# A change to a kernel

A Trainium2 kernel in raw Bass. Each change is traced through the code before it is run; then its result is given, and at the end why.

## The inputs

From the reference program:

~~~python
D_MODEL = 1024
BATCH = 1
SEQ = 256
DEPTH = 2
N_MIXERS = 2
N_SB_LAYERS = (DEPTH + 1) // 2
N_MLA_LAYERS = DEPTH // 2
Q_BLOCK = 128
EPS = 1e-6
SB_HEADS = 16
SB_HEAD_DIM = D_MODEL // SB_HEADS
MLA_HEADS = 16
MLA_Q_LORA = 256
MLA_KV_LORA = 128
MLA_NOPE_DIM = 64
MLA_ROPE_DIM = 32
MLA_V_DIM = 64
ROPE_THETA = 10000.0
D_FF = 2816
FFN_RESIDUAL_WEIGHT = 0.5
N_NORMS_PER_LAYER = 6
N_A_LAYERS = DEPTH // 2
N_B_LAYERS = DEPTH - N_A_LAYERS
M_HEADS = 4
M_DV = D_MODEL // M_HEADS
M_DK = M_DV // 2
M_CHUNK = 64
GATE_CAP = 15.0
M_QK_W = M_HEADS * M_DK
M_V_W = M_HEADS * M_DV
M_IN_COLS = 2 * M_QK_W + 2 * M_V_W + 2 * M_HEADS
M_SPLITS = [M_QK_W, 2 * M_QK_W, 2 * M_QK_W + M_V_W, 2 * M_QK_W + 2 * M_V_W, 2 * M_QK_W + 2 * M_V_W + M_HEADS]
A_HEAD_DIM = 64
A_Q_HEADS = D_MODEL // A_HEAD_DIM
A_KV_HEADS = 4
A_GROUP = A_Q_HEADS // A_KV_HEADS
WINDOW = 128
ROPE_DIM = A_HEAD_DIM // 4
ROPE_THETA_2 = 500000.0
D_FF_2 = 4 * D_MODEL
PLE_DIM = 256
LN_EPS = 1e-5
def setup_inputs(seed=0):
    out = dict(first_inputs(seed))
    for name, value in second_inputs(seed + 1).items():
        if name != "x":
            out[name + "_2"] = value
    return out
def setup_inputs(seed=0):
    import zlib
    import numpy as np
    out = dict(_drawn_inputs(seed))
    spreads = {}
    factors = {'a_b_igate_2': 64.0,
     'a_head_norm_g_2': 36.907,
     'kv_b_2': 8.0,
     'b_b_q_2': 50.167,
     'b_sinks_2': 8.0,
     'b_b_o_2': 4.262,
     'ple_b_gate_2': 8.0}
    for name, (base, spread) in spreads.items():
        noise = np.random.default_rng([zlib.crc32(name.encode()), seed]).standard_normal(out[name].shape)
        drawn = base * np.exp(spread * noise) if base else spread * noise
        out[name] = __import__('jax').numpy.asarray(drawn.astype(out[name].dtype))
    for name, factor in factors.items():
        out[name] = (out[name] * factor).astype(out[name].dtype)
    return out
~~~

## The kernel

This version passes the check below. Parts that the changes do not touch are left out, as marked.

~~~python
from contextlib import ExitStack
import numpy as np
import concourse.bass as bass
from concourse import mybir
F32 = mybir.dt.float32
F32R = mybir.dt.float32r
I32 = mybir.dt.int32
ALU = mybir.AluOpType
ACT = mybir.ActivationFunctionType
AX = mybir.AxisListType
P = 128
S = 256
T = S // P
D = 1024
KD = D // P
BANK = 512
RAW = 2
RING = 4
UNIT = 2048
GW = 256
FF = 2816
FG = FF // GW
FF2 = 4096
MG = FF2 // GW
EPS = 1e-6
LN_EPS = 1e-5
HEADS = 16
HD = 64
PAIRS = HEADS // 2
QB = 3 * P
NG = 12 * KD + 3
Q_LORA, KV_LORA, ROPE, NOPE = 256, 128, 32, 64
MLA_IN = Q_LORA + KV_LORA + ROPE
MLA_W = NOPE + ROPE
MLA_COPIES = (1, 4), (4, 16)
KV_HEADS = 4
ROPE2 = 16
M_HEADS = 4
M_DK = 128
M_DV = 256
# ... lines 41 to 47 left out
STAGE_UNITS = {"ffn": 3 * FG, "sb": 16, "mla": 9, "mlstm": 17, "swa": 10, "mlp": 2 * MG, "ple": 5}
# ... lines 49 to 52 left out
        self.eng, self.sem, self.n = eng, sem, 0
    def link(self, ins):
        self.n += 1
        ins.then_inc(self.sem, 1)
        self.eng.wait_ge(self.sem, self.n)
    def count(self, ins):
        self.n += 1
        ins.then_inc(self.sem, 1)
def inverse_frequencies(theta, width):
    return (np.float32(theta) ** (-(np.arange(0, width, 2, dtype=np.float32) / np.float32(width)))).astype(np.float32)
def build(nc, a, out):
    ctx = ExitStack()
    with ctx:
        def sb(name, shape, dt=F32):
            return ctx.enter_context(nc.sbuf_tensor(name, shape, dt))
        def sem(name):
            return ctx.enter_context(nc.semaphore(name))
        x = sb("x_rows", [P, T, D])
        xn = sb("scratch_rows", [P, T, D])
        xTh = sb("turned_high", [P, KD, S], F32R)
        xTl = sb("turned_low", [P, KD, S], F32R)
        raw = sb("weights_raw", [P, RAW, UNIT])
        whi = sb("weights_high", [P, RING, UNIT], F32R)
        wlo = sb("weights_low", [P, RING, UNIT], F32R)
# ... lines 77 to 79 left out
        vec = sb("row_vectors", [P, 3, D])
        gain_rows = sb("gain_rows", [NG, P])
        gain_cols = sb("gain_columns", [P, NG])
        ident = sb("identity", [P, P])
# ... lines 84 to 86 left out
        work = sb("work", [P, 13312])
# ... lines 88 to 91 left out
        causal = sb("causal_bias", [P, QB])
        window = sb("window_bias", [P, QB])
# ... lines 94 to 105 left out
        acc = ctx.enter_context(nc.psum_tensor("acc", [P, T, D], F32))
        wk = ctx.enter_context(nc.psum_tensor("wk", [P, 4, BANK], F32))
# ... lines 108 to 110 left out
        unit_done = sem("unit_done")
        x_loaded = [sem(f"x_loaded_{t}") for t in range(T)]
        result = sem("result_ready")
# ... lines 114 to 125 left out
        mix_turned = sem("mixed_turned")
        mix_high = sem("mixed_turned_high")
# ... lines 128 to 137 left out
        dve_chain = sem("dve_chain")
# ... lines 139 to 150 left out
        mixed = sem("mixed")
# ... lines 152 to 161 left out
        def quarter_units(w):
            return w.rearrange("(h k p) (c n) -> h c p k n", p=P, k=4, n=BANK)
# ... lines 164 to 175 left out
        plan, at = [], 0
# ... lines 177 to 180 left out
        def slot(tensor, u, k):
            return tensor[:, u % tensor.shape[1], :].rearrange("p (k n) -> p k n", k=k)
        NARROW = {}
        for name, U, _ in plan:
# ... lines 185 to 204 left out
        mla_qT = work[0:MLA_W, 3072:7168].rearrange("p (h s) -> p h s", s=S)
        mla_kT = work[0:MLA_W, 7168:11264].rearrange("p (h s) -> p h s", s=S)
        mla_v = work[:, 11264:13312].rearrange("p (t d) -> p t d", t=T)
        swa_q = work[:, 0:2048].rearrange("p (t h w) -> p t h w", t=T, h=HEADS)
        swa_kv = work[:, 2048:3072].rearrange("p (t n) -> p t n", t=T)
        swa_qT = work[0:HD, 3072:7168].rearrange("p (h s) -> p h s", s=S)
        swa_kT = work[0:HD, 7168:8192].rearrange("p (h s) -> p h s", s=S)
# ... lines 212 to 232 left out
        sin2 = trig[:, 32:48].rearrange("p (t n) -> p t n", t=T)
        cos1 = trig[:, 48:80].rearrange("p (t n) -> p t n", t=T)
        cos2 = trig[:, 80:96].rearrange("p (t n) -> p t n", t=T)
        NMAX, SUMS, RECIP, SINKX, SMALL = range(5)
# ... lines 237 to 243 stand in the diff
        ple_rows = work[:, 12800:13312].rearrange("p (t n) -> p t n", t=T)
        def rope(E, order, rows, sin, cos, n, at, tiles=range(T)):
            heads = rows.shape[2]
            shape = [P, T, heads, n]
            size = T * heads * n
            prods = [work[:, at + j * size:at + (j + 1) * size]
                     .rearrange("p (t h n) -> p t h n", t=T, h=heads) for j in range(4)]
            x1, x2 = rows[:, :, :, 0:n], rows[:, :, :, n:2 * n]
            for t in tiles:
                c = cos[:, t, :].unsqueeze(1).broadcast_to([P, heads, n])
                s_ = sin[:, t, :].unsqueeze(1).broadcast_to([P, heads, n])
                for dst, src, by in ((0, x1, c), (1, x2, s_), (2, x2, c), (3, x1, s_)):
                    last = E.tensor_tensor(prods[dst][:, t], src[:, t], by, ALU.mult)
                    if not (t == tiles[-1] and dst == 3):
                        order.count(last)
            order.link(last)
            for t in tiles:
                last = E.tensor_tensor(x1[:, t], prods[0][:, t], prods[1][:, t], ALU.subtract)
                order.count(last)
                last = E.tensor_tensor(x2[:, t], prods[2][:, t], prods[3][:, t], ALU.add)
# ... lines 264 to 269 stand in the diff
        def _(sp):
            def load(u, src, k, n):
                if u >= RAW:
                    sp.wait_ge(unit_ready, u - RAW + 1)
                sp.dma_start(slot(raw, u, k)[:, :, 0:n], src).then_inc(landed[u % RAW], 16)
# ... lines 275 to 283 left out
            def mlp(U, l):
# ... lines 285 to 288 left out
                for r in (MG - 2, MG - 1):
                    load(mlp_down_unit(U, r), mlp_down[l][r], 2, D)
            def quarters(U, w, col=0, halves=2):
                w = quarter_units(w[:, col:col + halves * BANK])
# ... lines 293 to 298 stand in the diff
                    load(U + j, w[j], 8, GW)
            for t in range(T):
                sp.dma_start(x[:, t, :], x_d[:, t, :]).then_inc(x_loaded[t], 16)
            sp.dma_start(gain_rows[0:12 * KD, :], g.rearrange("l n (k p) -> (l n k) p", p=P)).then_inc(gains_loaded, 16)
            sp.dma_start(gain_rows[12 * KD:12 * KD + 2, :],
                         a["mla_q_norm"].rearrange("l (k p) -> (l k) p", p=P)).then_inc(gains_loaded, 16)
            sp.dma_start(gain_rows[12 * KD + 2:NG, :], a["mla_kv_norm"]).then_inc(gains_loaded, 16)
# ... lines 306 to 308 left out
            for s, (name, U, n) in enumerate(plan):
# ... lines 310 to 316 left out
                if name == "mla":
                    w_in, w_uq, w_ukv = a["mla_w_in"][0], a["mla_w_uq"][0], a["mla_w_ukv"][0]
                    for h in range(2):
                        load(U + h, w_in[h * BANK:(h + 1) * BANK, :].rearrange("(k p) n -> p k n", p=P), 4, MLA_IN)
                    w_uq = w_uq.rearrange("(k p) n -> p k n", p=P)
# ... lines 322 to 328 stand in the diff
                    load(U + 4, w_in[:, 3 * D:3 * D + 2 * M_HEADS].rearrange("(k p) n -> p k n", p=P), 8, 2 * M_HEADS)
                    quarters(U + 5, w_in, D)
                    columns(U + 9, w_in, 0, 4)
                    quarters(U + 13, a["a_w_out_2"][0])
# ... lines 333 to 339 stand in the diff
                    sp.dma_start(ple_rows, a["p_2"][n].rearrange("b (t p) n -> p (b t) n", p=P)).then_inc(p_loaded, 16)
                    quarters(U, a["ple_w_gate_2"][n])
                    load(U + 4, row_units(a["ple_w_proj_2"][n])[0], 2, D)
# ... lines 343 to 349 left out
        def _(pool):
# ... lines 351 to 379 left out
                               a[b][0].partition_broadcast(P)).then_inc(ml["bias_loaded"], 16)
# ... lines 381 to 395 stand in the diff
                order.count(nc.gpsimd.memset(ml_bound, 0.0))
                order.link(nc.gpsimd.memset(ml_select, 0.0))
# ... lines 398 to 408 left out
            def swa_stage():
                pool.wait_ge(trig_ready, 1)
                pool.wait_ge(swa_s["rows_kept_v"], 1)
# ... lines 412 to 426 stand in the diff
                    pool.dma_start(vec[:, n % 3, 0:v.shape[0]], v.partition_broadcast(P)).then_inc(vec_loaded[n % 3], 16)
# ... lines 428 to 435 left out
            order = Chain(pool, pool_order)
# ... lines 437 to 450 left out
        def _(pe):
            def wait_unit(u):
                pe.wait_ge(unit_ready, u + 1)
# ... lines 454 to 457 left out
                return nc.tensor.matmul(dst, ll, rh, start=False, stop=last)
# ... lines 459 to 471 stand in the diff
                    dst = wk[:, k // 2, t * S + (k % 2) * P:t * S + (k % 2 + 1) * P]
# ... lines 473 to 548 left out
            def row_tile(u, dst, k0, t, n):
                wh, wl = slot(whi, u, 4), slot(wlo, u, 4)
                r = slice(t * P, (t + 1) * P)
                for k in range(4):
                    wait_turned(k0 + k, t)
                    mm = product(dst, (xTh[:, k0 + k, r], xTl[:, k0 + k, r]), (wh[:, k, 0:n], wl[:, k, 0:n]),
                                 k0 + k == 0, k0 + k == KD - 1)
                return mm
            def row_product(U, dst, halves=2, n=BANK, last=False, turn_second=None):
                for c in range(halves):
                    u = U + 2 * c
                    if c == 0 and turn_second is not None:
                        open_rows(u, lambda j, t: row_tile(u + j, dst(t, 0), 4 * j, t, n), turn_second)
                    elif last and c == halves - 1:
                        for t in range(T):
                            for h in range(2):
                                if t == 0:
                                    wait_unit(u + h)
                                mm = row_tile(u + h, dst(t, c), 4 * h, t, n)
                                if t == T - 1:
                                    mm.then_inc(unit_done, 1)
                            if t == 0:
                                mm.then_inc(result, 1)
                    else:
                        for h in range(2):
                            wait_unit(u + h)
# ... lines 575 to 580 stand in the diff
                    group_down(ffn_units(U, r + 1)[2], r % 2, r == 0)
# ... lines 582 to 614 left out
            def sb_stage(U, turn_second):
# ... lines 616 to 646 left out
                for step in range(HEADS + 5):
# ... lines 648 to 651 left out
                    if 0 <= step - 3 < HEADS:
                        tails(step - 3)
                    if step >= 5:
# ... lines 655 to 667 stand in the diff
                    pe.wait_ge(sm["probs_ready"], h + 1)
                    if h >= 2:
                        pe.wait_ge(sm["probs_kept"], h - 1)
                    for b in range(3):
                        mm = nc.tensor.transpose(wk[:, 2 + h % 2, b * P:(b + 1) * P], hid[:, h % 3, b * P:(b + 1) * P],
                                                 ident[:, :])
# ... lines 674 to 679 stand in the diff
                    nc.tensor.matmul(acc[:, 1, c], p[:, P:S], v(h, 0), start=True, stop=False)
# ... lines 681 to 692 stand in the diff
                    kept = (f - 4) // 2 + 1
                    pe.wait_ge(sm["fill_a" if f % 2 == 0 else "fill_v"], kept)
            def mla_stage(U, turn_second):
# ... lines 696 to 733 left out
                wh, wl = whi[:, u % RING, :], wlo[:, u % RING, :]
                for j in range(PAIRS):
                    f = 2 + j
                    fill_free(mla_s, f)
                    for e in range(2):
                        c = slice((2 * j + e) * P, (2 * j + e + 1) * P)
# ... lines 740 to 761 stand in the diff
                    fill_free(sm, f)
                    for e in range(2):
                        for t in range(T):
                            mm = nc.tensor.transpose(wk[0:width, (f + shift) % 4, e * S + t * P:e * S + (t + 1) * P],
                                                     rows[:, t, 2 * j + e, :], ident[:, :])
                    mm.then_inc(sm["fill_ready"], 1)
            def mlstm_stage(U, turn_second):
# ... lines 769 to 771 left out
                wh, wl = slot(whi, u, 8), slot(wlo, u, 8)
# ... lines 773 to 823 left out
                pe.wait_ge(ml["v_kept"], 1)
                for h in range(M_HEADS):
                    outputs(h)
            def swa_stage(U, turn_second):
                pe.wait_ge(ple_s["times"], 1)
# ... lines 829 to 846 stand in the diff
                wait_unit(u)
                wh, wl = slot(whi, u, 2), slot(wlo, u, 2)
# ... lines 849 to 866 left out
            for s, (name, U, n) in enumerate(plan):
# ... lines 868 to 872 left out
                def between(s=s, m=m):
                    if plan[s + 1][0] == "mlstm":
                        turn(m + 1, x, lambda t: (x_ready, T * (s + 1) - 1 + t), 0)
# ... lines 876 to 890 left out
                if name == "mlstm":
                    mlstm_stage(U, turn_second)
                if name == "swa":
# ... lines 894 to 900 stand in the diff
        @block.scalar
        def _(act):
            chain = Chain(act, act_chain)
            A = nc.scalar.activation
# ... lines 905 to 910 left out
            def split_to(u):
                while next_unit[0] < min(u, TOTAL):
                    split(next_unit[0])
                    next_unit[0] += 1
            def root_mean_square(src, t, at, half=False):
# ... lines 916 to 918 left out
                A(stat[:, at + 2:at + 3], stat[:, at:at + 1], ACT.Sqrt, scale=(4.0 if half else 1.0) / D,
                  bias=eps[:, 1:2] if half else eps[:, 0:1]).then_inc(std_ready, 1)
            def keep_turned(m, gain, t):
                r = slice(t * P, (t + 1) * P)
                for b in range(KD // 2):
                    act.wait_ge(turned, KD * m + 4 * t + b + 1)
                    if gain is None:
                        A(xTh[:, 2 * b:2 * b + 2, r], wk[:, b, t * S:(t + 1) * S].rearrange("p (k s) -> p k s", k=2),
                          ACT.Copy).then_inc(turned_high, 1)
                    else:
                        for k in (2 * b, 2 * b + 1):
# ... lines 930 to 939 stand in the diff
                    root_mean_square(x[:, t, :], t, 4 + t)
# ... lines 941 to 1050 left out
            def pair_high(j):
                act.wait_ge(sbs["out_ready"], 2 * j + 2)
                A(xTh[:, j, :], acc[:, j % 2, 0:S], ACT.Copy).then_inc(sbs["out_high"], 1)
            def keep_fills(sm, fills, first, dst, width, shift=0):
                for f in fills:
                    if f % 2 == 0:
                        act.wait_ge(sm["fill_ready"], f - first + 1)
# ... lines 1058 to 1064 stand in the diff
                        act.wait_ge(sm["out_ready"], h - 1)
                    A(probs_T[:, h % 2, :], wk[:, 2 + h % 2, 0:QB], ACT.Copy).then_inc(sm["probs_kept"], 1)
                act.preload_act_table_set("natural_log_exp_and_others")
                for h in range(HEADS):
                    act.wait_ge(sm["max_ready"], h + 1)
                    for t, c in ((0, slice(0, P)), (1, slice(P, QB))):
                        e, at = hid[:, h % 3, c], 2 * h + t
                        ins = A(e, e, ACT.Exp, bias=att_stat[:, NMAX, at:at + 1], accum_out=att_stat[:, SUMS, at:at + 1])
# ... lines 1073 to 1084 stand in the diff
                        chain.count(A(xn[:, t, at:at + width], acc[:, t, at:at + width], ACT.Square,
                                      accum_out=stat[:, 16 + 2 * t + j:17 + 2 * t + j]))
                    act.wait_ge(act_chain, chain.n)
                    for j, width in enumerate((Q_LORA, KV_LORA)):
                        A(stat[:, 20 + 2 * t + j:21 + 2 * t + j], stat[:, 16 + 2 * t + j:17 + 2 * t + j], ACT.Sqrt,
                          scale=1.0 / width, bias=eps[:, 0:1]).then_inc(mla_s["squares"], 1)
                def keep_c(t):
                    r = slice(t * P, (t + 1) * P)
                    act.wait_ge(mla_s["c_turned"], t + 1)
                    for k, src in enumerate((wk[:, 0, t * P:(t + 1) * P], wk[:, 0, S + t * P:S + (t + 1) * P], wk[:, 1, r])):
                        ins = A(xTh[:, k, r], src, ACT.Copy, scale=gain_cols[:, 96 + k:97 + k])
                        if k:
                            ins.then_inc(mla_s["c_high"], 1)
                squares(0)
                split_to(U + 4)
                keep_c(0)
                squares(1)
                keep_c(1)
                act.wait_ge(mla_s["q_rows"], 1)
# ... lines 1104 to 1112 stand in the diff
                for t in range(T):
                    A(ml_gate[:, t, :], acc[:, t, :], ACT.Sigmoid).then_inc(ml["o_kept"], 1)
                split_to(U + 9)
                act.wait_ge(ml["biased"], 1)
                A(ml_small[:, 0:16], ml_small[:, 0:16], ACT.Tanh, scale=1.0 / GATE_CAP).then_inc(ml["tanh"], 1)
# ... lines 1118 to 1125 left out
                for h in range(M_HEADS):
                    act.wait_ge(ml["bounded"], h + 1)
                    A(ml_decay[:, h, :], ml_decay[:, h, :], ACT.Exp).then_inc(ml["decay_ready"], 1)
                split_to(U + 14)
                for j in range(2):
                    act.wait_ge(unit_done, U + 10 + j)
                    A(ml_q[:, 2 * j:2 * j + 2, :].rearrange("p h s -> p (h s)"), wk[:, 1 + j, :], ACT.Copy,
                      scale=M_DK ** -0.5).then_inc(ml["q_kept"], 1)
                    split_to(U + 15)
# ... lines 1135 to 1145 stand in the diff
            before = None
            for s, (name, U, n) in enumerate(plan + [(None, TOTAL, 0)]):
                scaled = name in ("ffn", "sb", "mla")
# ... lines 1149 to 1167 left out
                    ffn(U, hidden, opened)
                    hidden, opened = hidden + FG, opened + 1
# ... lines 1170 to 1187 stand in the diff
        def _(dve):
            chain = Chain(dve, dve_chain)
# ... lines 1190 to 1194 left out
            def split_to(u):
                while next_unit[0] < min(u, TOTAL):
                    split(next_unit[0])
                    next_unit[0] += 1
            def keep_turned(m, gain, t):
                r = slice(t * P, (t + 1) * P)
                for b in range(KD // 2):
                    dve.wait_ge(turned_high, KD * m + 4 * t + b + 1)
                    if gain is None:
                        V.tensor_tensor(xTl[:, 2 * b:2 * b + 2, r], wk[:, b, t * S:(t + 1) * S].rearrange("p (k s) -> p k s", k=2),
                                        xTh[:, 2 * b:2 * b + 2, r].bitcast(F32), ALU.subtract).then_inc(turned_kept, 1)
                    else:
                        for k in (2 * b, 2 * b + 1):
                            ins = V.scalar_tensor_tensor(xTl[:, k, r], wk[:, b, t * S + (k % 2) * P:t * S + (k % 2 + 1) * P],
# ... lines 1209 to 1218 stand in the diff
            def wait_std():
                stds[0] += 1
# ... lines 1221 to 1350 left out
            def keep_fills(sm, fills, first, dst, width, shift=0):
                for f in fills:
                    if f % 2:
                        dve.wait_ge(sm["fill_ready"], f - first + 1)
# ... lines 1355 to 1361 stand in the diff
                        dve.wait_ge(sm["probs_turned"], h - 2)
                    e = hid[:, h % 3, 0:QB]
                    chain.link(V.scalar_tensor_tensor(e, wk[:, h % 2, 0:QB], scale, bias[:, :], ALU.mult, ALU.add))
                    both = att_stat[:, NMAX, 2 * h:2 * h + 2]
                    ins = V.tensor_reduce(both[:, 0:1], e[:, 0:P], AX.X, ALU.max, negate=True)
                    if sink:
                        chain.count(ins)
                    ins = V.tensor_reduce(both[:, 1:2], e[:, P:QB], AX.X, ALU.max, negate=True)
# ... lines 1370 to 1380 left out
                def outputs(c):
                    dve.wait_ge(sm["out_ready"], 8 * c + 8)
                    n = slice(HEADS * c, HEADS * c + HEADS)
                    if sink:
                        dve.wait_ge(sm["sink_exp"], c + 1)
# ... lines 1386 to 1388 left out
                    for t in range(T):
# ... lines 1390 to 1404 stand in the diff
                    dve.wait_ge(mla_s["squares"], 2 * t + 2)
                    chain.link(V.reciprocal(stat[:, 28 + 2 * t:30 + 2 * t], stat[:, 20 + 2 * t:22 + 2 * t]))
# ... lines 1407 to 1421 left out
                    V.tensor_copy(mla_kT[NOPE:MLA_W, 0, r], wk[NOPE:MLA_W, 1, S + t * P:S + (t + 1) * P]).then_inc(mla_s["c_kept"], 1)
# ... lines 1423 to 1429 left out
                V.tensor_copy(work[:, 0:D], acc[:, 0, :]).then_inc(mla_s["rows_kept_v"], 1)
                split_to(U + 5)
                dve.wait_ge(unit_done, U + 4)
                V.tensor_copy(work[:, 1536 + D:1536 + D + BANK], wk[:, 3, :]).then_inc(mla_s["fill_v"], 1)
                V.tensor_copy(work[:, 1536:1536 + D], acc[:, 1, :]).then_inc(mla_s["rows_kept_v"], 1)
                keep_fills(mla_s, range(2, 6), 2, mla_kT, NOPE, 2)
                dve.wait_ge(mla_s["fill_v"], 1)
# ... lines 1437 to 1450 stand in the diff
                dve.wait_ge(unit_done, U + 5)
                V.tensor_tensor(ml_pre, wk[:, 0, 0:16].rearrange("p (t n) -> p t n", t=T),
                                gate_bias[:, :].unsqueeze(1).broadcast_to([P, T, 8]), ALU.add).then_inc(ml["biased"], 1)
# ... lines 1454 to 1523 left out
                for t in range(T):
                    for h in range(M_HEADS):
                        c, j = slice(h * M_DV, (h + 1) * M_DV), T * h + t
# ... lines 1527 to 1554 stand in the diff
                if bias is not None:
                    for t in range(T):
                        chain.link(V.scalar_tensor_tensor(x[:, t, :], x[:, t, :], ALPHA, vec[:, bias % 3, :], ALU.mult, ALU.add))
                def add(t):
# ... lines 1559 to 1561 left out
                def normalize(t):
                    row = x[:, t, :]
                    halves = stat[:, 40 + 12 * t:52 + 12 * t]
# ... lines 1565 to 1636 left out
            for s, (name, U, n) in enumerate(plan + [(None, TOTAL, 0)]):
# ... lines 1638 to 1667 left out
                if name == "swa":
                    swa_stage(U, outs, nv)
# ... lines 1670 to 1676 stand in the diff
    import numpy as _np
# ... lines 1678 to 1688 left out
~~~

## The check

Each version is built for the chip and then run in the instruction-level simulator with its race detector on. The run must end, and the outputs must be finite and agree with the reference within bounds. A version can fail by a data race, a semaphore race, a deadlock, NaN or inf, wrong values, a read of memory that it has not written, or a refusal by the build. The simulator fills memory that was never written with NaN and refuses most reads of bytes that still belong to an earlier tile.

## Change 1, to the kernel above

~~~diff
--- before.py
+++ after.py
@@ -237,7 +237,7 @@
         ATT = ("rows_kept_v", "roped", "roped_v", "k_copied", "fill_ready", "fill_a", "fill_v", "v_kept", "scores_ready",
                "max_ready", "probs_ready", "probs_turned", "probs_kept", "out_ready", "sum_read", "sink_exp",
                "squares", "c_rows", "c_turned", "c_high", "c_kept")
-        mla_s = {n: sem("mla_" + n) for n in ATT + ("in_ready", "q_rows")}
+        mla_s = {n: sem("mla_" + n) for n in ATT + ("in_ready", "q_rows", "v_first")}
         swa_s = {n: sem("swa_" + n) for n in ATT}
         p_loaded = sem("ple_rows_loaded")
         ple_s = {n: sem("ple_" + n) for n in ("turned", "high", "kept", "biased", "gate", "projected", "times")}
@@ -264,6 +264,9 @@
                 if t < tiles[-1]:
                     order.count(last)
             return last
+        MIXED_AT = {"mla": 0, "mlstm": 2 * T, "swa": 3 * T}
+        def mix_bank(name, b):
+            return wk[:, b, :] if name == "mlstm" else acc[:, b, 0:BANK] if b < 2 else wk[:, b - 2, :]
         def diagonal(ap):
             return ap.rearrange("p (b n) -> p b n", n=P)[:, 0:3:2, :]
         @block.sync
@@ -293,6 +296,11 @@
                 for c in range(halves):
                     for h in range(2):
                         load(U + 2 * c + h, w[h, c], 4, BANK)
+            def by_rows(U, w):
+                w = quarter_units(w)
+                for h in range(2):
+                    for c in range(2):
+                        load(U + 2 * h + c, w[h, c], 4, BANK)
             def columns(U, w, col, n):
                 w = col_units(w[:, col:col + n * GW])
                 for j in range(n):
@@ -322,7 +330,7 @@
                     load(U + 2, w_uq[:, :, 0:D], 2, D)
                     load(U + 3, w_uq[:, :, D:D + BANK], 2, BANK)
                     load(U + 4, w_ukv.rearrange("(k p) n -> p k n", p=P), 1, UNIT)
-                    quarters(U + 5, a["mla_w_out"][0])
+                    by_rows(U + 5, a["mla_w_out"][0])
                 if name == "mlstm":
                     w_in = a["a_w_in_2"][0]
                     quarters(U, w_in, 2 * D)
@@ -333,7 +341,7 @@
                 if name == "swa":
                     quarters(U, a["kv_w_2"], 0, 1)
                     quarters(U + 2, a["b_w_q_2"][0])
-                    quarters(U + 6, a["b_w_o_2"][0])
+                    by_rows(U + 6, a["b_w_o_2"][0])
                 if name == "ple":
                     if s > 1:
                         sp.wait_ge(x_ready, T * (s - 1))
@@ -381,15 +389,13 @@
             pool.dma_start(sinks[:, :], a["b_sinks_2"][0].partition_broadcast(P)).then_inc(sinks_loaded, 16)
             def mla_stage():
                 pool.wait_ge(trig_ready, 1)
+                pool.wait_ge(mla_s["c_kept"], 8)
+                for h, end in MLA_COPIES:
+                    pool.dma_start(mla_kT[NOPE:MLA_W, h:end, :],
+                                   mla_kT[NOPE:MLA_W, 0:1, :].broadcast_to([ROPE, end - h, S])).then_inc(mla_s["k_copied"], 16)
                 pool.wait_ge(mla_s["fill_a"], 1)
                 pool.wait_ge(mla_s["rows_kept_v"], 1)
                 rope(nc.gpsimd, order, mla_q[:, :, :, NOPE:MLA_W], sin1, cos1, ROPE // 2, 3072, [0]).then_inc(mla_s["roped"], 1)
-                pool.wait_ge(mla_s["roped"], 1)
-                pool.wait_ge(mla_s["c_kept"], 8)
-                for h, end in MLA_COPIES:
-                    nc.gpsimd.tensor_copy(mla_kT[NOPE:MLA_W, h:end, :],
-                                          mla_kT[NOPE:MLA_W, 0:1, :].broadcast_to([ROPE, end - h, S]),
-                                          ).then_inc(mla_s["k_copied"], 1)
             def mlstm_stage(s, nv):
                 if s:
                     pool.wait_ge(x_ready, T * s)
@@ -412,15 +418,15 @@
                 k = swa_kv[:, :, 0:KV_HEADS * HD].rearrange("p t (h w) -> p t h w", w=HD)
                 rope(nc.gpsimd, order, k[:, :, :, 0:ROPE2], sin2, cos2, ROPE2 // 2, 8192).then_inc(swa_s["roped"], 1)
                 pool.wait_ge(swa_s["roped"], 1)
-                pool.wait_ge(swa_s["rows_kept_v"], 2)
-                rope(nc.gpsimd, order, swa_q[:, :, :, 0:ROPE2], sin2, cos2, ROPE2 // 2, 8192, [0]).then_inc(swa_s["roped"], 1)
+                pool.wait_ge(swa_s["rows_kept_v"], 3)
+                rope(nc.gpsimd, order, swa_q[:, :, 8:HEADS, 0:ROPE2], sin2, cos2, ROPE2 // 2, 8192).then_inc(swa_s["roped"], 1)
             def vectors(upto):
                 while sent[0] < min(upto, len(VECTORS)):
                     n = sent[0]
                     if n >= 3:
                         _, s, j = VECTORS[n - 3]
                         if STAGES[s] == "swa" and j < 2:
-                            pool.wait_ge(*((swa_s["rows_kept_v"], 1), (swa_s["roped_v"], 1))[j])
+                            pool.wait_ge(swa_s["rows_kept_v"], (1, 3)[j])
                         else:
                             pool.wait_ge(x_ready, T * (s + 1))
                     v = VECTORS[n][0]
@@ -459,13 +465,22 @@
             fresh, mix_fresh = [None] * T, [None]
             def turn_mixed(o):
                 for t in range(T):
-                    pe.wait_ge(mixed, T * o + t + 1)
+                    pe.wait_ge(mixed, MIXED_AT["mlstm"] + t + 1)
                     for k in range(KD):
                         mm = nc.tensor.transpose(wk[:, k // 2, (k % 2) * S + t * P:(k % 2) * S + (t + 1) * P],
                                                  xn[:, t, k * P:(k + 1) * P], ident[:, :])
                         if t == T - 1 and k % 2:
                             mm.then_inc(mix_turned, 1)
                 mix_fresh[0] = o
+            def turn_half(name, c):
+                for t in range(T):
+                    pe.wait_ge(mixed, MIXED_AT[name] + T * c + t + 1)
+                    for k in range(4 * c, 4 * c + 4):
+                        at = (k % 2) * S + t * P
+                        mm = nc.tensor.transpose(mix_bank(name, k // 2)[:, at:at + P], xn[:, t, k * P:(k + 1) * P],
+                                                 ident[:, :])
+                        if t == T - 1 and k % 2:
+                            mm.then_inc(mix_turned, 1)
             def turn(m, src, ready, t, scaled=False):
                 pe.wait_ge(*ready(t))
                 for k in range(KD):
@@ -575,6 +590,24 @@
                             for t in range(T):
                                 mm = row_tile(u + h, dst(t, c), 4 * h, t, n)
                             mm.then_inc(unit_done, 1)
+            def out_product(U, name, o):
+                mix_fresh[0] = o
+                for c in range(2):
+                    wait_unit(U + c)
+                    for t in range(T):
+                        mm = row_tile(U + c, acc[:, t, c * BANK:(c + 1) * BANK], 0, t, BANK)
+                    mm.then_inc(unit_done, 1)
+                    if c == 0:
+                        turn_half(name, 1)
+                for t in range(T):
+                    for c in range(2):
+                        if t == 0:
+                            wait_unit(U + 2 + c)
+                        mm = row_tile(U + 2 + c, acc[:, t, c * BANK:(c + 1) * BANK], 4, t, BANK)
+                        if t == T - 1:
+                            mm.then_inc(unit_done, 1)
+                    if t == 0:
+                        mm.then_inc(result, 1)
             def ffn(U, H, turn_second, between):
                 def down(r):
                     pe.wait_ge(hidden_ready, H + r + 1)
@@ -655,13 +688,28 @@
                         values(step - 5)
                 pe.wait_ge(sbs["out_kept"], PAIRS)
                 row_product(U + 12, lambda t, c: acc[:, t, c * BANK:(c + 1) * BANK], last=True)
-            def attention(sm, qT, kT, v):
+            def attention(name, sm, qT, kT, v, between):
+                late = name == "swa"
+                def turn_late(i):
+                    if i == 0:
+                        pe.wait_ge(sm["roped"], 2)
+                    for b in range(2):
+                        if i:
+                            pe.wait_ge(sm["fill_v" if b else "fill_a"], 4)
+                        for e in range(2):
+                            for t in range(T):
+                                at = BANK + e * S + t * P
+                                mm = nc.tensor.transpose(acc[0:HD, b, at:at + P], swa_q[:, t, 8 + 4 * i + 2 * b + e, :],
+                                                         ident[:, :])
+                        mm.then_inc(sm["fill_ready"], 1)
                 def scores(h):
                     s = wk[:, h % 2, :]
                     if h >= 2:
                         pe.wait_ge(sm["max_ready"], h - 1)
+                    if late and h >= 8 and h % 2 == 0:
+                        pe.wait_ge(sm["fill_v" if h % 4 else "fill_a"], 4 + (h >= 12))
                     if sm is mla_s and h == MLA_COPIES[1][0]:
-                        pe.wait_ge(sm["k_copied"], 2)
+                        pe.wait_ge(sm["k_copied"], 32)
                     nc.tensor.matmul(s[:, 0:P], qT[:, h, 0:P], kT(h)[:, 0:P], start=True, stop=True)
                     nc.tensor.matmul(s[:, P:QB], qT[:, h, P:S], kT(h), start=True, stop=True).then_inc(sm["scores_ready"], 1)
                 def turn_probs(h):
@@ -674,6 +722,11 @@
                     mm.then_inc(sm["probs_turned"], 1)
                 def values(h):
                     pe.wait_ge(sm["probs_kept"], h + 1)
+                    if name == "mla" and h == 0:
+                        pe.wait_ge(sm["v_kept"], 2)
+                    if late and h == 8:
+                        pe.wait_ge(sm["fill_a"], 5)
+                        pe.wait_ge(sm["fill_v"], 5)
                     c = slice(h * HD, (h + 1) * HD)
                     p = probs_T[:, h % 2, :]
                     nc.tensor.matmul(acc[:, 0, c], p[:, 0:P], v(h, 0), start=True, stop=True)
@@ -681,12 +734,17 @@
                     nc.tensor.matmul(acc[:, 1, c], p[:, S:QB], v(h, 1), start=False, stop=True).then_inc(sm["out_ready"], 1)
                 scores(0)
                 scores(1)
+                between()
                 for h in range(HEADS):
                     if h + 2 < HEADS:
                         scores(h + 2)
                     turn_probs(h)
                     if h:
                         values(h - 1)
+                    if late and h in (4, 5):
+                        turn_late(h - 4)
+                    if h == HEADS - 3:
+                        turn_half(name, 0)
                 values(HEADS - 1)
             def fill_free(sm, f):
                 if f >= 4:
@@ -740,22 +798,24 @@
                         mm = product(wk[:, (f + 2) % 4, e * S:(e + 1) * S], (wh[:, c], wl[:, c]), (xTh[:, 2, :], xTl[:, 2, :]), True, True)
                     mm.then_inc(mla_s["fill_ready"], 1)
                 pe.wait_ge(mla_s["rows_kept_v"], 2)
-                wh, wl = slot(whi, u, HEADS), slot(wlo, u, HEADS)
-                for t in range(T):
+                def v_tile(t):
+                    wh, wl = slot(whi, u, HEADS), slot(wlo, u, HEADS)
                     r = slice(t * P, (t + 1) * P)
                     for c in range(2):
                         h = slice(8 * c, 8 * c + 8)
                         mm = product(acc[:, t, c * BANK:(c + 1) * BANK], (xTh[:, 2, r], xTl[:, 2, r]),
                                      (wh[:, h, NOPE:P], wl[:, h, NOPE:P]), True, True)
-                mm.then_inc(unit_done, 1)
+                    return mm
+                v_tile(0).then_inc(mla_s["v_first"], 1)
                 pe.wait_ge(mla_s["roped"], 1)
                 pe.wait_ge(mla_s["roped_v"], 1)
                 turn_heads(mla_s, 10, mla_q, HEADS, MLA_W, 2)
                 pe.wait_ge(mla_s["fill_a"], 9)
                 pe.wait_ge(mla_s["fill_v"], 9)
-                pe.wait_ge(mla_s["k_copied"], 1)
-                pe.wait_ge(mla_s["v_kept"], 1)
-                attention(mla_s, mla_qT, lambda h: mla_kT[:, h, :], lambda h, t: mla_v[:, t, h * HD:(h + 1) * HD])
+                pe.wait_ge(mla_s["k_copied"], 16)
+                def between():
+                    v_tile(1).then_inc(unit_done, 1)
+                attention("mla", mla_s, mla_qT, lambda h: mla_kT[:, h, :], lambda h, t: mla_v[:, t, h * HD:(h + 1) * HD], between)
             def turn_heads(sm, f0, rows, heads, width, shift=0):
                 for j in range(heads // 2):
                     f = f0 + j
@@ -829,18 +889,25 @@
                 row_product(U, lambda t, c: acc[:, t, BANK:D], halves=1, turn_second=turn_second)
                 row_product(U + 2, lambda t, c: acc[:, t, 0:BANK], halves=1)
                 pe.wait_ge(swa_s["rows_kept_v"], 1)
-                row_product(U + 4, lambda t, c: acc[:, t, BANK:D], halves=1)
+                def second_half(h, t):
+                    return row_tile(U + 4 + h, acc[:, t, BANK:D], 4 * h, t, BANK)
                 k = swa_kv[:, :, 0:KV_HEADS * HD].rearrange("p t (h w) -> p t h w", w=HD)
+                wait_unit(U + 4)
+                second_half(0, 0)
                 pe.wait_ge(swa_s["roped"], 1)
                 turn_heads(swa_s, 0, k, KV_HEADS, HD, 2)
-                pe.wait_ge(swa_s["roped"], 2)
+                second_half(0, 1).then_inc(unit_done, 1)
                 pe.wait_ge(swa_s["roped_v"], 1)
-                turn_heads(swa_s, 2, swa_q, HEADS, HD, 2)
-                pe.wait_ge(swa_s["fill_a"], 5)
-                pe.wait_ge(swa_s["fill_v"], 5)
+                turn_heads(swa_s, 2, swa_q, 8, HD, 2)
+                wait_unit(U + 5)
+                second_half(1, 0)
+                pe.wait_ge(swa_s["fill_a"], 3)
+                pe.wait_ge(swa_s["fill_v"], 3)
+                def between():
+                    second_half(1, 1).then_inc(unit_done, 1)
                 group = HEADS // KV_HEADS
-                attention(swa_s, swa_qT, lambda h: swa_kT[:, h // group, :],
-                          lambda h, t: swa_kv[:, t, (KV_HEADS + h // group) * HD:(KV_HEADS + h // group + 1) * HD])
+                attention("swa", swa_s, swa_qT, lambda h: swa_kT[:, h // group, :],
+                          lambda h, t: swa_kv[:, t, (KV_HEADS + h // group) * HD:(KV_HEADS + h // group + 1) * HD], between)
             def ple_stage(U, n, turn_second):
                 row_product(U, lambda t, c: acc[:, t, c * BANK:(c + 1) * BANK], last=True, turn_second=turn_second)
                 u = U + 4
@@ -894,7 +961,10 @@
                     swa_stage(U, turn_second)
                 if name == "ple":
                     ple_stage(U, n, turn_second)
-                if name in ("mla", "mlstm", "swa"):
+                if name in ("mla", "swa"):
+                    out_product(U + STAGE_UNITS[name] - 4, name, outs)
+                    outs += 1
+                if name == "mlstm":
                     turn_mixed(outs)
                     outs += 1
                     row_product(U + STAGE_UNITS[name] - 4, lambda t, c: acc[:, t, c * BANK:(c + 1) * BANK], last=True)
@@ -930,10 +1000,11 @@
                             ins = A(xTh[:, k, r], wk[:, b, t * S + (k % 2) * P:t * S + (k % 2 + 1) * P], ACT.Copy,
                                     scale=gain[:, k:k + 1])
                         ins.then_inc(turned_high, 1)
-            def keep_mixed(o):
-                for b in range(KD // 2):
+            def keep_mixed(name, o, pairs):
+                for b in pairs:
                     act.wait_ge(mix_turned, KD // 2 * o + b + 1)
-                    A(xTh[:, 2 * b:2 * b + 2, :].rearrange("p k s -> p (k s)"), wk[:, b, :], ACT.Copy).then_inc(mix_high, 1)
+                    A(xTh[:, 2 * b:2 * b + 2, :].rearrange("p k s -> p (k s)"), mix_bank(name, b),
+                      ACT.Copy).then_inc(mix_high, 1)
             def enter_first(m, gain):
                 for t in range(T):
                     act.wait_ge(x_loaded[t], 16)
@@ -1058,7 +1129,7 @@
                         j = f - fills[0]
                         A(dst[0:width, 2 * j:2 * j + 2, :], wk[0:width, (f + shift) % 4, :].rearrange(
                             "p (e s) -> p e s", e=2), ACT.Copy).then_inc(sm["fill_a"], 1)
-            def attention(sm, sink):
+            def attention(name, o, sm, sink):
                 def keep_probs(h):
                     act.wait_ge(sm["probs_turned"], h + 1)
                     if h >= 2:
@@ -1073,12 +1144,18 @@
                     ins.then_inc(sm["probs_ready"], 1)
                     if h:
                         keep_probs(h - 1)
+                    if sink and h in (5, 6):
+                        act.wait_ge(sm["fill_ready"], 2 * h - 3)
+                        A(swa_qT[:, 4 * h - 12:4 * h - 10, :], acc[0:HD, 0, BANK:D].rearrange("p (e s) -> p e s", e=2),
+                          ACT.Copy).then_inc(sm["fill_a"], 1)
+                    if h == HEADS - 2:
+                        keep_mixed(name, o, range(2))
                     if sink and h in (8, HEADS - 1):
                         c = slice(0, HEADS) if h == 8 else slice(HEADS, 2 * HEADS)
                         act.wait_ge(sm["sum_read"], (h + 1) // 8)
                         A(att_stat[:, SMALL, c], att_stat[:, SINKX, c], ACT.Exp).then_inc(sm["sink_exp"], 1)
                 keep_probs(HEADS - 1)
-            def mla_stage(U):
+            def mla_stage(U, o):
                 def squares(t):
                     act.wait_ge(*((unit_done, U + 2) if t else (mla_s["in_ready"], 1)))
                     for j, (at, width) in enumerate(((0, Q_LORA), (Q_LORA, KV_LORA))):
@@ -1104,9 +1181,11 @@
                 A(work[:, D:D + BANK], wk[:, 2, :], ACT.Copy).then_inc(mla_s["fill_a"], 1)
                 split_to(U + 5)
                 keep_fills(mla_s, range(2, 10), 2, mla_kT, NOPE, 2)
+                split_to(U + 6)
+                keep_fills(mla_s, range(10, 18), 2, mla_qT, MLA_W, 2)
                 split_to(U + 7)
-                keep_fills(mla_s, range(10, 18), 2, mla_qT, MLA_W, 2)
-                attention(mla_s, False)
+                attention("mla", o, mla_s, False)
+                split_to(U + 8)
             def mlstm_stage(U):
                 split_to(U + 8)
                 act.wait_ge(unit_done, U + 4)
@@ -1135,11 +1214,13 @@
                 act.preload_act_table_set("sqrt_and_others")
                 act.wait_ge(ml["var_ready"], 1)
                 A(ml_half, ml_var, ACT.Sqrt, bias=eps[:, 2:3]).then_inc(ml["dev_ready"], 1)
-            def swa_stage(U):
+            def swa_stage(U, o):
+                split_to(U + 7)
+                keep_fills(swa_s, range(0, 2), 0, swa_kT, HD, 2)
+                keep_fills(swa_s, range(2, 6), 0, swa_qT, HD, 2)
                 split_to(U + 8)
-                keep_fills(swa_s, range(0, 2), 0, swa_kT, HD, 2)
-                keep_fills(swa_s, range(2, 10), 0, swa_qT, HD, 2)
-                attention(swa_s, True)
+                attention("swa", o, swa_s, True)
+                split_to(U + 9)
             m = hidden = norms = opened = outs = 0
             act.preload_act_table_set("sqrt_and_others")
             act.wait_ge(eps_ready, 3)
@@ -1170,18 +1251,18 @@
                 if name == "sb":
                     sb_stage(U)
                 if name == "mla":
-                    mla_stage(U)
+                    mla_stage(U, outs)
                 if name == "mlp":
                     mlp(U, hidden, opened, n)
                     hidden, opened = hidden + MG, opened + 2
                 if name == "mlstm":
                     mlstm_stage(U)
                 if name == "swa":
-                    swa_stage(U)
+                    swa_stage(U, outs)
                 if name == "ple":
                     split_to(U + 6)
                 if name in ("mla", "mlstm", "swa"):
-                    keep_mixed(outs)
+                    keep_mixed(name, outs, range(0 if name == "mlstm" else 2, KD // 2))
                     outs += 1
                     split_to(U + STAGE_UNITS[name] + 2)
         @block.vector
@@ -1209,10 +1290,10 @@
                                                          gain[:, k:k + 1], xTh[:, k, r].bitcast(F32),
                                                          ALU.mult, ALU.subtract)
                         ins.then_inc(turned_kept, 1)
-            def keep_mixed(o):
-                for b in range(KD // 2):
+            def keep_mixed(name, o, pairs):
+                for b in pairs:
                     dve.wait_ge(mix_high, KD // 2 * o + b + 1)
-                    V.tensor_tensor(xTl[:, 2 * b:2 * b + 2, :].rearrange("p k s -> p (k s)"), wk[:, b, :],
+                    V.tensor_tensor(xTl[:, 2 * b:2 * b + 2, :].rearrange("p k s -> p (k s)"), mix_bank(name, b),
                                     xTh[:, 2 * b:2 * b + 2, :].rearrange("p k s -> p (k s)").bitcast(F32),
                                     ALU.subtract).then_inc(mix_kept, 1)
             stds = [0]
@@ -1355,7 +1436,7 @@
                         j = f - fills[0]
                         V.tensor_copy(dst[0:width, 2 * j:2 * j + 2, :], wk[0:width, (f + shift) % 4, :].rearrange(
                             "p (e s) -> p e s", e=2)).then_inc(sm["fill_v"], 1)
-            def attention(sm, scale, bias, sink, mixed_before):
+            def attention(name, o, U, sm, scale, bias, sink, after_two):
                 def maxima(h):
                     dve.wait_ge(sm["scores_ready"], h + 1)
                     if h >= 3:
@@ -1390,15 +1471,24 @@
                         ins = V.tensor_tensor(xn[:, t, c * BANK:(c + 1) * BANK].rearrange("p (h w) -> p h w", w=HD),
                                               acc[:, t, c * BANK:(c + 1) * BANK].rearrange("p (h w) -> p h w", w=HD),
                                               r[:, :, t:t + 1].broadcast_to([P, 8, HD]), ALU.mult)
-                        if c:
-                            ins.then_inc(mixed, 1)
+                        ins.then_inc(mixed, 1)
                 for h in range(HEADS):
                     maxima(h)
+                    if h == 1:
+                        after_two()
+                    if h in (3, 9):
+                        split_to(U + STAGE_UNITS[name] - 3 + h // 9)
+                    if sink and h in (6, 7):
+                        dve.wait_ge(sm["fill_ready"], 2 * h - 4)
+                        V.tensor_copy(swa_qT[:, 4 * h - 14:4 * h - 12, :], acc[0:HD, 1, BANK:D].rearrange(
+                            "p (e s) -> p e s", e=2)).then_inc(sm["fill_v"], 1)
                     if h in (7, 15) and sink:
                         sink_terms(h // 8)
                     if h == 11:
                         outputs(0)
+                keep_mixed(name, o, range(2))
                 outputs(1)
+                split_to(U + STAGE_UNITS[name] - 1)
             def mla_stage(U, outs):
                 k_rows = xn[:, :, 3 * P + NOPE:3 * P + MLA_W]
                 def rows(t):
@@ -1437,14 +1527,13 @@
                 dve.wait_ge(mla_s["rows_kept_v"], 2)
                 rope(V, chain, mla_q[:, :, :, NOPE:MLA_W], sin1, cos1, ROPE // 2, 3072, [1]).then_inc(mla_s["roped_v"], 1)
                 keep_fills(mla_s, range(6, 10), 2, mla_kT[:, 8:], NOPE, 2)
-                split_to(U + 7)
-                dve.wait_ge(unit_done, U + 5)
-                for t in range(T):
-                    ins = V.tensor_copy(mla_v[:, t, :], acc[:, t, :])
-                ins.then_inc(mla_s["v_kept"], 1)
+                def keep_v(t):
+                    dve.wait_ge(*((unit_done, U + 5) if t else (mla_s["v_first"], 1)))
+                    V.tensor_copy(mla_v[:, t, :], acc[:, t, :]).then_inc(mla_s["v_kept"], 1)
+                keep_v(0)
                 keep_fills(mla_s, range(10, 18), 2, mla_qT, MLA_W, 2)
                 dve.wait_ge(bias_ready, 3)
-                attention(mla_s, MLA_W ** -0.5, causal, False, outs)
+                attention("mla", outs, U, mla_s, MLA_W ** -0.5, causal, False, lambda: keep_v(1))
             def mlstm_stage(U):
                 split_to(U + 9)
                 dve.wait_ge(ml["bias_loaded"], 32)
@@ -1527,28 +1616,35 @@
                         ins = V.tensor_scalar(xn[:, t, c], xn[:, t, c], ml_scale[:, j:j + 1], None, ALU.mult)
                         ins.then_inc(mixed, 1) if h == M_HEADS - 1 else chain.count(ins)
             def swa_stage(U, outs, nv):
-                split_to(U + 5)
+                split_to(U + 4)
                 dve.wait_ge(unit_done, U + 2)
                 dve.wait_ge(vec_loaded[nv % 3], 16 * (nv // 3 + 1))
                 for t in range(T):
                     ins = V.tensor_tensor(swa_kv[:, t, :], acc[:, t, BANK:D], vec[:, nv % 3, 0:BANK], ALU.add)
                 ins.then_inc(swa_s["rows_kept_v"], 1)
-                split_to(U + 7)
-                dve.wait_ge(unit_done, U + 6)
+                split_to(U + 6)
                 nv += 1
                 dve.wait_ge(vec_loaded[nv % 3], 16 * (nv // 3 + 1))
-                V.tensor_tensor(work[:, 0:D], acc[:, 0, :], vec[:, nv % 3, :], ALU.add).then_inc(swa_s["rows_kept_v"], 1)
-                chain.link(V.tensor_tensor(work[:, D:2 * D], acc[:, 1, :], vec[:, nv % 3, :], ALU.add))
+                def keep_rows(c):
+                    dve.wait_ge(unit_done, U + 4 + 2 * c)
+                    n = slice(c * BANK, (c + 1) * BANK)
+                    for t in range(T):
+                        ins = V.tensor_tensor(work[:, t * D + c * BANK:t * D + (c + 1) * BANK], acc[:, t, n],
+                                              vec[:, nv % 3, n], ALU.add)
+                        if t == 0:
+                            chain.count(ins)
+                    ins.then_inc(swa_s["rows_kept_v"], 1)
+                keep_rows(0)
+                dve.wait_ge(dve_chain, chain.n)
+                dve.wait_ge(swa_s["rows_kept_v"], 2)
                 dve.wait_ge(trig_ready, 1)
-                dve.wait_ge(swa_s["roped"], 1)
-                rope(V, chain, swa_q[:, :, :, 0:ROPE2], sin2, cos2, ROPE2 // 2, 8192, [1]).then_inc(swa_s["roped_v"], 1)
-                split_to(U + 8)
+                rope(V, chain, swa_q[:, :, 0:8, 0:ROPE2], sin2, cos2, ROPE2 // 2, 9216).then_inc(swa_s["roped_v"], 1)
                 keep_fills(swa_s, range(0, 2), 0, swa_kT, HD, 2)
-                keep_fills(swa_s, range(2, 10), 0, swa_qT, HD, 2)
+                keep_fills(swa_s, range(2, 6), 0, swa_qT, HD, 2)
                 dve.wait_ge(bias_ready, 3)
                 dve.wait_ge(sinks_loaded, 16)
                 chain.link(V.tensor_scalar(minus_sinks[:, :], sinks[:, :], -1.0, None, ALU.mult))
-                attention(swa_s, HD ** -0.5, window, True, outs)
+                attention("swa", outs, U, swa_s, HD ** -0.5, window, True, lambda: keep_rows(1))
             def leave_norm(s, U, norms, nv, bias, m):
                 for n in (nv, nv + 1) + ((bias,) if bias is not None else ()):
                     dve.wait_ge(vec_loaded[n % 3], 16 * (n // 3 + 1))
@@ -1670,7 +1766,7 @@
                 if name == "ple":
                     split_to(U + 6)
                 if name in ("mla", "mlstm", "swa"):
-                    keep_mixed(outs)
+                    keep_mixed(name, outs, range(0 if name == "mlstm" else 2, KD // 2))
                     outs += 1
                     split_to(U + STAGE_UNITS[name] + 2)
 def kernel(**inputs):
~~~

### Trace

1. Hunks in the diff's order.
 - `v_first` joins `mla_s`. `MIXED_AT` and `mix_bank` are new; for mla and swa, pairs 0 and 1 go to `acc[:, 0/1, 0:BANK]` and pairs 2 and 3 to `wk` 0 and 1.
 - SP: `by_rows` reorders the output weights of mla (U+5) and swa (U+6).
 - Pool: the mla copies of `mla_kT[64:96]` become two DMAs ahead of rope, `k_copied` +16 each. In swa, rope takes heads 8..15 after `rows_kept_v` 3, and the vector slot wait becomes 3.
 - PE: `turn_half`, `out_product`, `turn_late`, later waits in `scores` and `values`, `v_tile` split in two, `second_half` split in four.
 - ACT: late fills from `acc`, `keep_mixed` by pairs, moved splits.
 - DVE: the same for `xTl`; `keep_v`, `keep_rows`, rope scratch 9216, `mixed` incremented four times, moved splits.

2. `mixed` counts. Mla outputs give 2 x T = 4, mlstm gives 2 and swa gives 4. `MIXED_AT` of 0, 4 and 6 fits the order mla, mlstm, swa. `mix_turned` rises 2 + 2 per stage, matching `KD // 2 * o + b + 1`.

3. Do the early transposes overwrite unread attention output? `turn_half(name, 0)` for t=0 waits only for `mixed` base+1, yet k=2,3 write `acc[:, 1, 0:BANK]`, which DVE reads for t=1. It runs at h=13, after `scores(15)`, whose line `pe.wait_ge(sm["max_ready"], h - 1)` is 14. Maxima(13) follows `outputs(0)` (h=11) on DVE, whose queue is strict FIFO, so the t=1 read is earlier. Values then write banks 1 and 3 only, while ACT and DVE read banks 0 and 2.

4. Second half: `turn_half(name, 1)` writes `wk` 0 and 1 after `mixed` base+3, which follows maxima(15). `out_product` c=0 reuses banks 0 and 2. The body of `wait_turned` is partly left out; taken as a wait on the kept pair, pair 0 frees bank 0 and pair 1 is needed before t=1 starts bank 2. For c=1, `turn_half` has waited for base+4, so banks 1 and 3 are read. The start flag falls only on k=0, and no other start enters those banks before k0=4.

5. Swa accumulation. Bank 1 gets `second_half(0, 0)`, then bank 3 gets `(0, 1)`, with head transposes only in `wk` between. `(1, 0)` and `(1, 1)` then accumulate. `unit_done` reaches U+5 and U+6; `keep_rows(1)` waits for U+4+2 = U+6. `keep_rows(0)` waits for U+4, given by the first four units.

6. Swa late fills. Early fills 0..5 give `fill_ready` 6, `fill_a` 3, `fill_v` 3. `turn_late(0)` gives 7 and 8, `turn_late(1)` 9 and 10. ACT waits at h=5,6 are 7 and 9; DVE waits at h=6,7 are 8 and 10. Destinations are 8:10, 12:14 on ACT and 10:12, 14:16 on DVE, matching sources 8+4i+2b+e. Scores 8, 10, 12, 14 wait for a4, v4, a5, v5. `values(8)` waits for both at 5.

7. Can that circle? `turn_late(1)` on PE at h=5 needs `fill_v` 4, made after maxima(6), which needs scores(6), issued at PE h=4. It needs `fill_a` 4, made by ACT h=5 after keep_probs(4), which needs turn_probs(4), also at h=4. `turn_late(0)` needs `roped` 2, which needs `rows_kept_v` 3, made after maxima(1), and `between()` comes earlier. No circle. ACT at h=14 waits for the turn at PE h=13, which stands behind PE's waits for exp 13 and probs_kept 13 and itself waits for `mixed` from `outputs(0)`, all earlier.

8. Rope scratch: Pool k uses 8192..8448, Pool late q 8192..8704 after its own `roped` wait, DVE 4 x 128 from 9216 to 9728. DVE's range is disjoint from Pool's two, and `swa_kT` ends at 8192. Head ranges 0:8 and 8:16 are disjoint too. Before its rope, DVE waits for both its chain and `rows_kept_v` 2.

9. Unit rings. Swa DVE splits U+6 at h=3, U+7 at h=9, U+8 after `outputs(1)`; the slot of U+8 held U+4, done at `second_half(0, 1)`. Mla splits U+5, U+6, U+7 likewise, and U+8 comes after `v_tile(1)`. SP's load of u needs unit u-2 ready; ACT's split of U+6 before mla attention needs U+4 ready, which DVE has done at `split_to(U + 5)`. The body of `split` is left out.

10. Mla v. `v_tile(0)` gives `v_first`, DVE copies `acc[:, 0, :]`, `v_tile(1)` gives `unit_done` U+5, and `keep_v(1)` runs after maxima(1). `values(0)` waits for `v_kept` 2 before writing bank 0. The v matrices reach `mla_v` in time.

11. The DVE parameter `mixed_before` is removed. Some lines of `attention` are left out, so a remaining use cannot be excluded; none is printed.

12. The mla copies. Pool waits for `c_kept` 8, then issues DMA A (heads 1..3) and DMA B (heads 4..15) back to back, both with `.then_inc(mla_s["k_copied"], 16)`. Is the DMA operand legal? SBUF to SBUF with partition as dim 0 and a repeated source: yes, each destination element is named once.

13. Who can meet PE's first wait, `pe.wait_ge(sm["k_copied"], 16)` in mla form? Nothing waits for A before B is issued; Pool goes straight on to `fill_a` and rope. `roped` only shows the DMAs were issued. The Trainium skill's DMA page says up to 16 engines each post +1 independently, that a semaphore shared by two DMAs in flight can pass a wait before the first has landed, and that one semaphore per in-flight slot is needed. So 10 from A and 6 from B can satisfy 16.

14. Consequence: `scores(1)` reads `mla_kT[:, 1, :]` including partitions 64..95, which A may not have written. The removed form was two Pool copies of +1 each, on a FIFO engine. The later wait for 32 before head 4 is sound, since it is the total, but it comes after scores 1..3. No other PE wait covers A: `fill_a` 9 and `fill_v` 9 concern partitions 0..63 of k.

15. Weighing: banks, counts and unit rings close on the printed lines. What stays open is the wait for 16 on a semaphore that two unordered DMAs raise to 32. It exists on every schedule as a wait that different increments can meet, whatever the timing. The resulting unordered read of `mla_kT` is secondary. The forecast is a semaphore race reported on `k_copied`; the remaining doubt is whether the detector treats DMAs of one queue as ordered.

Verdict before the run: it fails with a semaphore race (chance of passing: 27 in 100).

### Result

The version failed with a semaphore race.

~~~text
SemaphoreRace: PE (I-5982) waits for semaphore $189 mla_k_copied >= 16, which can be met by Pool (I-682) (incremented it to 16) and also by Pool (I-683) (incremented it to 32): on hardware the wait may pass after either.
~~~

## Trying a fix

Steps 12 to 14 found this: PE (I-5982) waits for mla_k_copied >= 16, while Pool's DMAs I-682 and I-683 raise it to 16 and 32 unordered. The first wait must take the full 32, which needs no new semaphore and leaves the copies ahead of rope.

~~~diff
--- before.py
+++ after.py
@@ -813,5 +813,5 @@
                 pe.wait_ge(mla_s["fill_a"], 9)
                 pe.wait_ge(mla_s["fill_v"], 9)
-                pe.wait_ge(mla_s["k_copied"], 16)
+                pe.wait_ge(mla_s["k_copied"], 32)
                 def between():
                     v_tile(1).then_inc(unit_done, 1)
~~~

Only the sum of both DMAs reaches 32, so the wait can be met in one way and covers heads 1 to 15; the wait before head 4 becomes redundant. Both DMAs are issued before Pool's rope and depend only on c_kept, so no circle arises. The remaining risk is a second fault behind the first, in the acc bank reuse, the swa late fills or the left-out bodies of split and wait_turned. Chance of passing: 76 in 100.

The patched version passed the check.

The pass confirms that a wait for 32 can be met in only one way; the version was not run on a chip. The patch cures the fault with more order than needed: `scores(0)` to `scores(3)` now wait for heads 4 to 15 too, so that overlap is lost. "must take the full 32" is too strong: a semaphore for each DMA would also do. "depend only on c_kept" is false: Pool first runs `pool.wait_ge(trig_ready, 1)`.

## Why change 1 failed

The Trainium skill's DMA page gives the rule: the engines post their +1 independently, so on a semaphore that DMAs in flight share, only a wait for their full total is sound. Before the change a compute instruction's increment came at its completion, on a strict FIFO queue, so PE's wait for 1 meant the first `nc.gpsimd.tensor_copy`. By that page PE could, on a chip, pass the wait for 16 in the failing version and read `mla_kT` for head 1 before the first DMA has landed (not run).

The trace in hindsight. The forecast was right, by the right cause; steps 12 and 13 decided it.

Step 14 is loose in "`fill_a` 9 and `fill_v` 9 concern partitions 0..63 of k". Each 9 is one block of rows, four k fills and four fills of `mla_qT` over 96 partitions. The conclusion stands, since none covers partitions 64 to 95 of `mla_kT` for head 1.

The result settles step 15's doubt: the detector does not order two DMAs of one queue for this wait. Steps 4, 9 and 11 rested on left-out lines (`wait_turned`, `split`, the rest of DVE `attention`). The patched version keeps those parts unchanged, and passes in the simulator.

To carry over. When compute copies that share a semaphore become DMAs, check every wait for less than the total of the DMAs in flight together: with two of 16 each, only 32 shows that a given one of them has landed.
